# A change to a kernel

A Trainium2 kernel in raw Bass. Each change is traced through the code before it is run; then its result is given, and at the end why.

## The inputs

From the reference program:

~~~python
D_MODEL = 1024
BATCH = 1
SEQ = 256
DEPTH = 2
HEAD_DIM = 64
N_HEADS = 4
MIX_WIDTH = N_HEADS * HEAD_DIM
N_BRANCH = 4
NORM_EPS = 1e-6
MASK_VALUE = -1e30
SB_QBLOCK = 128
RWKV_DECAY_LORA = 64
RWKV_AAA_LORA = 64
RWKV_MV_LORA = 32
RWKV_GATE_LORA = 128
RWKV_GN_EPS = 64e-5
MOBA_BLOCK = 256
MOBA_TOPK = 3
MOBA_QCHUNK = 32
ROPE_THETA = 500000.0
ROPE_DIM = HEAD_DIM // 4
HGRN_CHUNK = 16
D_FF = -(-(8 * D_MODEL) // (3 * 256)) * 256
SB_COLS = 3 * MIX_WIDTH
RWKV_COLS = 3 * MIX_WIDTH + RWKV_DECAY_LORA + RWKV_AAA_LORA + RWKV_GATE_LORA
MOBA_COLS = 3 * MIX_WIDTH
HGRN_COLS = 4 * MIX_WIDTH
SB_OFF = 0
RWKV_OFF = SB_OFF + SB_COLS
MOBA_OFF = RWKV_OFF + RWKV_COLS
HGRN_OFF = MOBA_OFF + MOBA_COLS
GATE_OFF = HGRN_OFF + HGRN_COLS
IN_COLS = GATE_OFF + N_BRANCH * D_MODEL
DEPTH_2 = 1
GRID_W = 64
CTX_LEN = 256
MLA_HEADS = 8
QK_NOPE = 128
QK_ROPE = 64
V_DIM = 128
Q_LORA = 384
KV_LORA = 256
ROPE_BASE = 10000.0
ROPE_PAIRS = QK_ROPE // 4
Q_BLOCK = 128
ML_HEADS = 4
def setup_inputs(seed=0):
    out = dict(first_inputs(seed))
    for name, value in second_inputs(seed + 1).items():
        if name != "x":
            out[name + "_2"] = value
    return out
def setup_inputs(seed=0):
    import zlib
    import numpy as np
    out = dict(_drawn_inputs(seed))
    spreads = {}
    factors = {'rwkv_k_k': 5.491,
     'rwkv_gn_w': 5.96,
     'rwkv_gn_b': 6.034,
     'rwkv_v0': 5.82,
     'hgrn_gn_g': 6.109,
     'final_g': 2.674,
     'ctx_2': 3.308,
     'b_mod_2': 3.99,
     'norm1_2': 8.0,
     'q_norm_2': 8.0,
     'w_uq_2': 3.894,
     'kv_norm_2': 8.0,
     'conv_b_2': 8.0,
     'ml_norm_2': 8.0,
     'ml_skip_2': 8.0,
     'norm2_2': 8.0,
     'final_norm_2': 2.803}
    for name, (base, spread) in spreads.items():
        noise = np.random.default_rng([zlib.crc32(name.encode()), seed]).standard_normal(out[name].shape)
        drawn = base * np.exp(spread * noise) if base else spread * noise
        out[name] = jnp.asarray(drawn.astype(out[name].dtype))
    for name, factor in factors.items():
        out[name] = (out[name] * factor).astype(out[name].dtype)
    return out
~~~

## The kernel

This version passes the check below. Parts that the changes do not touch are left out, as marked.

~~~python
from contextlib import ExitStack
import numpy as np
import concourse.bass as bass
from concourse import mybir
ALU = mybir.AluOpType
ACT = mybir.ActivationFunctionType
F32 = mybir.dt.float32
I32 = mybir.dt.int32
U32 = mybir.dt.uint32
AX = mybir.AxisListType.X
L = 2
DFF = 2816
# ... lines 13 to 20 left out
NSLOT = 3
# ... lines 22 to 24 left out
def constants():
# ... lines 26 to 53 left out
    ch = np.arange(128) % 64
# ... lines 55 to 82 left out
    misc = np.zeros((128, 32), np.float32)
# ... lines 84 to 101 left out
        arrays.append(np.ascontiguousarray(np.concatenate([parts[k] for k in names], 1)))
# ... lines 103 to 121 left out
class Line:
# ... lines 123 to 129 left out
    def mark(self, *names):
        for name in names:
            assert not self.final or self.table[name] == (self.sem, self.n), name
            self.table[name] = (self.sem, self.n)
    def wait_ge(self, *names):
        for name in names:
            if name is None or (not self.final and name not in self.table):
                continue
            self.wait_at(*self.table[name])
# ... lines 139 to 145 left out
    def tt(self, out, x, y, op):
        self.own()
        return self.e.tensor_tensor(out, x, y, op)
    def ts(self, out, x, s1, op0, s2=None, op1=None):
        self.own()
        if s2 is None:
            return self.e.tensor_scalar(out, x, s1, None, op0)
        return self.e.tensor_scalar(out, x, s1, s2, op0, op1)
    def stt(self, out, x, s, y, op0, op1):
        self.own()
        return self.e.scalar_tensor_tensor(out=out, in0=x, scalar=s, in1=y, op0=op0, op1=op1)
# ... lines 157 to 159 left out
    def recip(self, out, x):
        self.own()
        return self.e.reciprocal(out, x)
# ... lines 163 to 168 left out
    def act(self, out, x, f, scale=1.0, bias=None, accum=None):
        self.own()
        kw = {}
        if bias is not None:
            kw["bias"] = bias
        if accum is not None:
            kw["accum_out"] = accum
        return self.e.activation(out, x, f, scale=scale, **kw)
# ... lines 177 to 185 left out
    def then_inc(self, sem, n):
        return self
class Counter:
    def wait_ge(self, sem, value):
        return Counted()
    def matmul(self, *a, **k):
        return Counted()
# ... lines 193 to 213 left out
        for _ in range(n):
# ... lines 215 to 218 left out
def build(nc, a, outs, coff, ooff, ocols):
    with ExitStack() as ctx:
# ... lines 221 to 224 left out
        s_slot = [sem(f"s_slot{i}_landed") for i in range(NSLOT + MORE + LOWER)]
# ... lines 226 to 232 left out
        with nc.sbuf_tensor("high", [128, RLEN], F32) as high:
            pass
        rarena = ctx.enter_context(nc.sbuf_tensor("rarena", [128, RLEN], mybir.dt.float32r))
        banks = [ctx.enter_context(nc.psum_tensor(f"ps{i}", [128, 512], F32)) for i in range(8)]
# ... lines 237 to 278 left out
        misc = lambda i: c("misc")[:, i:i + 1]
        flat = lambda z: z.rearrange("p a b -> p (a b)")
# ... lines 281 to 324 left out
        mark = place["top"]
# ... lines 326 to 356 left out
        R.S = alloc(2, 2, 64)
# ... lines 358 to 455 left out
        E = Space()
        E.h2 = alloc(8, 256)
        E.h2t = halves(flat(E.h2))
        E.xs = alloc(8, 128)
        E.sq = flat(E.xs).rearrange("p (a n) -> p a n", a=4)
        E.lg = alloc(2, 16)
        E.rsc = alloc(2)
        E.aff = alloc(2, 16)
        E.rs = alloc(2, 3)
        E.sr = alloc(2, 4)
        E.gg = alloc(8)
        assert place["top"] <= LOW - LOWER * SLOT
        place["top"] = LOW
        E.bi = alloc(2, 512)
        E.Sm = alloc(2, 512)
        E.hid = alloc(2, 512)
        assert place["top"] <= ARENA - MORE * SLOT
        crow = flat(cc)
        top16 = flat(E.hid)
        E.at = halves(top16[:, 0:512])
        E.mx, E.ixu, E.ixf = (top16[:, 512 + 32 * i:544 + 32 * i] for i in range(3))
        E.SG = halves(low[:, top_2 - 256:top_2 + 768])
        assert coff["e16"][1] >= 768
        E.SGT = flat(E.bi).rearrange("p (a n) -> p a n", a=4)
        E.hT = flat(E.hid).rearrange("p (a n) -> p a n", a=8)
        E.y = flat(E.hid)
        E.g2b, E.fb = flat(E.SG), flat(E.Sm)
        E.ot = halves(flat(x))
        table, slot_of, bank_of = {}, {}, {}
        ps = lambda name: banks[bank_of.get(name, 0)][:, :]
        wslot = lambda name: slots[slot_of.get(name, 0)]
        IN1 = [("hq", 2560, 512, "cccc"), ("hg", 3072, 512, "01cc"), ("sq", 0, 512, "cccc"), ("sv", 512, 256, "01"),
               ("mq", 1792, 512, "cccc"), ("mv", 2304, 256, "01")]
        gate_col = lambda n, ch: 3584 + 1024 * n + 512 * ch
# ... lines 490 to 502 left out
        FJOBS += [("d", (half, kc), k0) for half in range(2) for kc in range(3) for k0 in range(0, 8 if kc < 2 else 6, 4)]
# ... lines 504 to 509 left out
        TJOBS = []
        for nm, c0, w, N in IN2:
# ... lines 512 to 520 left out
        V_ORDER = [1, 0, 3, 2]
# ... lines 522 to 530 left out
        def sync_program(S):
            turn = {"n": 0}
            held, landed = {}, {}
            def load(name, *pieces, at=None):
# ... lines 535 to 538 left out
                S.wait_ge(held.get(i))
                for view, src in pieces:
                    S.e.dma_start(view(slots[i]), src).then_inc(s_slot[i], 16)
# ... lines 542 to 545 left out
            def columns(name, view, k, c0, w):
                load(name, (lambda t: t[:, 0:k * w], view[:, k * c0:k * (c0 + w)]))
# ... lines 548 to 568 left out
            S.e.dma_start(col[:, :], a["cols"]).then_inc(s_first, 16)
            S.e.dma_start(flat(x), a["x"]).then_inc(s_first, 16)
            for l in range(L):
                for c0, w in RP_LOADS:
                    columns(f"{l}w{c0}", a["w_in"][l], 8, c0, w)
                    if l == 0 and c0 == RP_LOADS[0][0]:
                        S.e.dma_start(cst0[:, :], a["cst0"]).then_inc(s_cst0, 16)
                if l == 0:
                    S.e.dma_start(early, a["early"]).then_inc(s_par, 16)
                    S.e.dma_start(late, a["late"]).then_inc(s_par, 16)
# ... lines 579 to 585 left out
                for _ in mods:
# ... lines 587 to 589 left out
                for half in range(2):
                    columns(f"{l}o{half}", a["w_out"][l], 8, 512 * half, 512)
                for j in FJOBS:
                    if j[0] == "f" and j[2] == 0:
                        load(fname(l, j), (lambda t: t, a["w_ffn_up"][l, j[1]]))
                    if j[0] == "d" and j[2] == 0:
                        half, kc = j[1]
                        nk = 8 if kc < 2 else 6
                        load(fname(l, j), (lambda t: t[:, 0:nk * 512],
                                           a["w_ffn_down"][l, half, :, 4096 * kc:4096 * kc + 512 * nk]))
            for nm, c0, w, N in IN2:
                for s0 in range(0, w, 512):
                    columns(f"t{nm}{s0}", a["w_in_2"], 8, c0 + s0, min(512, w - s0))
            for ch in range(2):
                columns(f"uq{ch}", a["w_uq_2"], 3, 768 * ch, 768)
            load("qkblk", (lambda t: t[:, 0:2048], a["qk_blocks"]))
            for ch in range(2):
# ... lines 607 to 628 stand in the diff
            turn = {"m": 0, "p": 0, "f": 0, "w": 0}
            pool = {"m": [0, 1, 2, 3, 4], "p": [5, 6, 7], "f": list(range(8)), "w": list(range(8))}
            freed = {}
            ident, ones = c("ident"), c("ones")
            def take_bank(i, made, release):
                PE.wait_ge(freed.get(i))
                bank_of[made] = i
                freed[i] = release
                return banks[i]
            def take(kind, made, release):
                which = pool[kind]
                turn[kind] += 1
                return take_bank(which[(turn[kind] - 1) % len(which)], made, release)
# ... lines 642 to 652 left out
            def units(l, nm, c0, w, parts):
                wt = halves(wslot(f"{l}w{c0}")[:, 0:8 * w], 8)
# ... lines 655 to 677 left out
            def modulation(l):
                PE.wait_ge("cc")
                for g3 in MOD_PARTS[l]:
                    b = take_bank(5, f"mod{g3}.ps", f"mod{g3}.row")
                    for kq in range(4):
# ... lines 683 to 688 left out
                        ins.then_inc(*PE(f"mod{g3}{kq}.used"))
# ... lines 690 to 697 left out
            def rwkv(l):
# ... lines 699 to 728 left out
                one(b[:, :], c("blk"), flat(R.t1)).then_inc(*PE(f"{l}kn.ps"))
# ... lines 730 to 732 left out
                one(b[:, :], c("blk"), flat(R.t1)).then_inc(*PE(f"{l}bo.ps"))
# ... lines 734 to 791 left out
                for t in range(2):
                    if t:
                        PE.wait_ge(f"{l}S")
# ... lines 795 to 821 left out
                    if t == 0:
# ... lines 823 to 828 left out
                        ins.then_inc(*PE(f"{l}S.ps"))
# ... lines 830 to 837 left out
            def stick(l):
# ... lines 839 to 841 left out
                for pr in range(2):
                    hds = (2 * pr, 2 * pr + 1)
                    bs = {hd: take("m", f"{l}sz{hd}.ps", f"{l}lk{hd}") for hd in hds}
                    for hd in hds:
                        one(bs[hd][:, 0:256], kh(hd)[:, 0:128], qh(hd))
                    for hd in hds:
                        one(bs[hd][:, 256:384], kh(hd)[:, 128:256], qh(hd)[:, 128:256]).then_inc(*PE(f"{l}sz{hd}.ps"))
# ... lines 849 to 852 left out
                for pr in range(2):
                    hds = (2 * pr, 2 * pr + 1)
                    bs = {hd: take("m", f"{l}sa{hd}.ps", f"{l}sa{hd}") for hd in hds}
# ... lines 856 to 878 left out
            def moba(l):
# ... lines 880 to 887 left out
                for pr in range(2):
                    hds = (2 * pr, 2 * pr + 1)
                    PE.wait_ge(f"{l}mqk")
                    bs = {hd: take("m", f"{l}ms{hd}.ps", f"{l}mp{hd}") for hd in hds}
# ... lines 892 to 895 left out
                    for hd in hds:
                        PE.e.matmul(bs[hd][:, 0:128], ident, ng, start=False, stop=False)
                        PE.e.matmul(bs[hd][:, 256:384], ident, ng, start=False, stop=True).then_inc(*PE(f"{l}ms{hd}.ps"))
# ... lines 899 to 915 left out
            def hgrn(l):
                bs = [take("m", f"{l}hs{n}.ps", f"{l}hs{n}") for n in range(2)]
# ... lines 918 to 925 left out
                for lev in range(8):
                    bs = [take("m", f"{l}hl{lev}{n}.ps", f"{l}hl{lev}{n}") for n in range(2)]
# ... lines 928 to 974 left out
            def ffn(l):
                turn["f"], turn["m"] = 0, 4
                for m, j in enumerate(FJOBS):
# ... lines 978 to 997 left out
                    else:
                        half, kc = j[1]
                        k0 = 8 * kc + j[2]
                        if k0 == 0:
                            bs = [take_bank(4 * half + i, f"{l}dn{half}{i}.ps", f"{l}x{4 * half + i}") for i in range(4)]
                        for i in range(4):
# ... lines 1004 to 1009 left out
                            if k0 + kn == 22:
                                ins.then_inc(*PE(f"{l}dn{half}{i}.ps"))
# ... lines 1012 to 1014 left out
            for l in range(L):
                pool["m"], pool["p"] = [0, 1, 2, 3, 4], [5, 6, 7]
                rw = rwkv(l)
                for n, i in enumerate(RP):
                    c0, w = next(z for z in RP_LOADS if z[0] <= 768 + 128 * i)
                    ld = f"{l}w{c0}"
# ... lines 1021 to 1025 left out
                    PE.wait_ge(ld)
# ... lines 1027 to 1053 left out
                for half in range(2):
                    w = halves(wslot(f"{l}o{half}")[:, 0:4096], 8)
                    for m in range(4):
                        i = 4 * half + m
                        PE.wait_ge(f"{l}o{half}")
# ... lines 1059 to 1066 left out
            def columns_of(m, part):
                nm, ld, z, o, n, N, end = TJOBS[m]
# ... lines 1069 to 1118 left out
            for j in range(2):
                PE.wait_ge(f"qp{2 * j + 1}0")
                b = take("m", f"qr{j}.ps", f"qr{j}")
                one(b[:, :], c("arot"), flat(T.qpe[:, 2 * j:2 * j + 2, :])).then_inc(*PE(f"qr{j}.ps"))
# ... lines 1123 to 1173 left out
            def stats():
# ... lines 1175 to 1202 left out
                for y, nm, read in ((1, "bf", "lg"), (0, "bi", "gr")):
                    b = take_bank(7, f"{nm}.ps", read)
                    for d in range(2):
                        order = [0, 1, 2, 3] if d == 0 else V_ORDER
# ... lines 1207 to 1225 left out
                one(b[:, 0:32], c("flip"), flat(T.XT[:, 1, :, :])).then_inc(*PE("gn.ps"))
# ... lines 1227 to 1286 left out
            PE.wait_ge("to0")
            bs = [take_bank(i, f"tx{i}.ps", f"x2{i}") for i in range(4)]
# ... lines 1289 to 1297 left out
            PE.wait_ge("to1")
# ... lines 1299 to 1323 left out
            for hh in range(2):
                for t in range(2):
                    b = take_bank(2 * t + hh, f"h2{t}{hh}.ps", f"h2{t}{hh}")
                    transposes([(b[:, 128 * i:128 * i + 128], E.h2[:, 4 * hh + i, 128 * t:128 * t + 128])
                                for i in range(4)]).then_inc(*PE(f"h2{t}{hh}.ps"))
# ... lines 1329 to 1356 left out
            def residual(t, hh):
                for i in range(4):
                    PE.e.matmul(banks[4 + 2 * t + hh][:, 128 * i:128 * i + 128], x[:, 4 * hh + i, 128 * t:128 * t + 128],
# ... lines 1360 to 1365 left out
            between = {(0, "gate", i): (lambda i=i: first_tokens(i + 2)) for i in range(6)}
            between[0, "gate", 6] = slots_of_tokens
            for z in range(2):
                between[0, "up", 4 + z] = lambda z=z: turned_weights(z)
                between[0, "up", 6 + z] = lambda z=z: row("g2b", 6 + z, z, lambda i: mod[:, 40 + i, 0:1])
                for g_ in range(3):
                    between[g_, "down", z] = lambda g_=g_, z=z: tokens_of(g_ + 1, z)
                between[3, "down", z] = lambda z=z: row("fb", z, z, lambda i: pc("final_norm_2", i))
                for t in range(2):
                    between[1, "gate", 1 + 2 * t + z] = lambda t=t, z=z: residual(t, z)
            def stream(g_, nm, lhs, bs):
                for k in range(8):
                    w = wslot(f"e{g_}{nm}{k}").rearrange("p (e n) -> p e n", e=4)
                    PE.wait_ge(f"e{g_}{nm}{k}", f"xs0{k}" if (g_, nm) == (0, "gate") else None)
                    for ch in range(2):
                        for e_ in range(4):
                            ins = PE.e.matmul(bs[ch][32 * e_:32 * e_ + 32, :], lhs(k, e_),
                                              w[:, e_, 512 * ch:512 * ch + 512], start=k == 0, stop=k == 7)
                    ins.then_inc(*PE(f"e{g_}{nm}{k}.used"))
                    if (g_, nm, k) in between:
# ... lines 1386 to 1394 stand in the diff
                        ins = PE.e.matmul(banks[4 + 2 * t + ch][:, :], E.SGT[:, g_, 128 * t:128 * t + 128],
                                          E.y[:, 512 * ch:512 * ch + 512], start=g_ == 0, stop=g_ == 3)
                        if g_ == 3:
                            ins.then_inc(*PE(f"acc{t}{ch}"))
            for g_ in range(4):
                mine = lambda k, e_: E.xs[:, k, 32 * e_:32 * e_ + 32]
                if g_:
                    PE.wait_ge(f"xg{g_}1")
                bs = [take_bank(ch, f"eg{g_}{ch}.ps", f"eg{g_}{ch}") for ch in range(2)]
                stream(g_, "gate", mine, bs)
                bs = [take_bank(2 + ch, f"eu{g_}{ch}.ps", f"eu{g_}{ch}") for ch in range(2)]
                stream(g_, "up", mine, bs)
                PE.wait_ge(f"eu{g_}1")
                for ch in range(2):
                    b = take_bank(ch, f"et{g_}{ch}.ps", f"et{g_}{ch}")
                    transposes([(b[:, 128 * i:128 * i + 128], E.hid[:, ch, 128 * i:128 * i + 128])
# ... lines 1411 to 1418 stand in the diff
                return A.act(out, z, Copy)
            def squares(name, sq, src, D):
                A.act(sq, src, ACT.Square, scale=float(D) ** -0.5).then_inc(*A(f"{name}.sq"))
            def inverse_root(name, rs, eps=misc(1)):
                A.wait_ge(f"{name}.ss")
                A.act(rs, ps(f"{name}.ss")[:, 0:rs.shape[1]], Ln, bias=eps).then_inc(*A(f"{name}.ln"))
                A.act(rs, rs, Exp, scale=-0.5).then_inc(*A(f"{name}.rs"))
            def evict(l, nm, i, out, f=Copy, scale=1.0, bias=None, name=None):
                A.wait_ge(f"{l}{nm}{i}.ps")
                A.act(out, ps(f"{l}{nm}{i}.ps")[:, 0:256], f, scale=scale, bias=bias).then_inc(
# ... lines 1429 to 1473 left out
            def rwkv(l):
# ... lines 1475 to 1479 left out
                for i in range(2):
                    A.act(R.av[:, i, :], ps(f"{l}av.ps")[:, 256 * i:256 * i + 256], Tanh, scale=0.5,
                          bias=ha0[:, l, i:i + 1]).then_inc(*A())
# ... lines 1483 to 1489 left out
                if l:
                    yield
                    A.wait_ge(f"{l}vg.ps")
                    for i in range(2):
                        A.act(R.vg[:, i, :], ps(f"{l}vg.ps")[:, 256 * i:256 * i + 256], Tanh, scale=0.5,
                              bias=hv0[:, i:i + 1]).then_inc(*A())
# ... lines 1496 to 1520 left out
                A.act(R.st[:, 1, :], R.st[:, 1, :], Ln, scale=1.0 / 64, bias=misc(2)).then_inc(*A())
# ... lines 1522 to 1524 left out
            def stick(l):
# ... lines 1526 to 1531 left out
                A.act(K.az, K.az, Ln, bias=misc(0)).then_inc(*A(f"{l}az"))
# ... lines 1533 to 1555 left out
            def hgrn(l):
                yield from none(9)
                A.wait_ge(f"{l}hvar")
                A.act(H.st[:, 1, :], H.st[:, 1, :], Ln, scale=1.0 / 64, bias=misc(1)).then_inc(*A())
# ... lines 1560 to 1562 left out
            def split(l, m):
                j = FJOBS[m]
                A.wait_ge(fname(l, j), f"{l}s{m - 3}.used" if m > 2 else None)
                high_part(f"{l}sh{m}", F.buf[m % 3][:, 0, 0:fwidth(j)],
                          wslot(fname(l, j))[:, foff(j):foff(j) + fwidth(j)])
            def split2(m):
                nm, ld, z, o, n, N, end = TJOBS[m]
                A.wait_ge(ld, tused(m - 3))
                high_part(f"tsh{m}", tbuf(m)[:, 0, 0:8 * n], wslot(ld)[:, 2048 * z:2048 * z + 8 * n])
            def context(m):
# ... lines 1573 to 1577 left out
                if 26 <= m < 30:
                    for i in (2 * m - 52, 2 * m - 51):
                        A.wait_ge(f"cn.t{i}")
                        A.act(fr(T.hc[:, 0, 0, i, :]), T.ymla[:, i, :], ACT.Identity, bias=mod[:, i, 1:2]).then_inc(
# ... lines 1582 to 1604 left out
            def begin(l, i, name):
                A.wait_ge(name)
                A.act(B.xg[:, i, :], x[:, i, :], Copy, scale=pc(("norm1_g", l), i)).then_inc(*A(f"{l}xg{i}"))
                A.act(B.gates[:, i, :], x[:, i, :], ACT.Square, scale=1.0 / 32).then_inc(*A())
            A.wait_at(s_first, 32)
            for l in range(L):
                if l == 0:
                    for i in range(4, 8):
                        A.act(B.xg[:, i, :], x[:, i, :], Copy, scale=pc(("norm1_g", 0), i)).then_inc(*A(f"0xg{i}"))
# ... lines 1614 to 1630 left out
                if l == 1:
                    A.e.dma_start(flat(T.ctxT), a["ctx"]).then_inc(s_ctx, 16)
# ... lines 1633 to 1636 left out
                for i in range(8):
                    A.wait_ge(f"{l}xo{i}")
                    A.act(fr(F.hh[:, i, :]), x[:, i, :], Copy, scale=pc(("norm2_g", l), i)).then_inc(*A(f"{l}n2.hi{i}"))
# ... lines 1640 to 1652 left out
            for i in range(8):
                A.wait_ge(f"ln.t{i}")
                A.act(fr(T.hc[:, 1, 0, i, :]), T.ymla[:, i, :], ACT.Identity, bias=mod[:, i, 0:1]).then_inc(*A())
                A.act(T.hx[:, i, :], T.ymla[:, i, :], ACT.Identity, bias=mod[:, i, 0:1]).then_inc(*A(f"hx{i}"))
            inverse_root("fin", T.rs1)
            def xm_out(lo):
                for i in (lo, lo + 1):
                    A.wait_ge(f"xm{i}.ps", "gate_rows.used")
# ... lines 1661 to 1685 left out
            for h in range(2):
                A.wait_ge(f"qk{h}.ps")
                A.act(T.qk[:, 4 * h:4 * h + 4, :], v4(ps(f"qk{h}.ps")), Copy, scale=1.0 / 16).then_inc(*A(f"qk{h}"))
# ... lines 1689 to 1732 left out
            def stats():
# ... lines 1734 to 1738 left out
                A.act(s0, s0, Ln, bias=misc(0)[0:64]).then_inc(*A("lsig"))
# ... lines 1740 to 1754 left out
            for i in range(8):
                A.act(T.xs[:, i, :], T.xc[:, i, 256:512], Copy, scale=pc("ml_skip_2", i)).then_inc(*A(f"xs_{i}"))
# ... lines 1757 to 1761 left out
            def cell(d, q):
                for hd in (q, q + 2):
# ... lines 1764 to 1768 left out
                    for s4 in range(4):
                        A.act(T.AE[d, q][:, s4, :], ps(f"mb{d}{hd}.ps")[:, 0:256], ACT.Relu,
                              bias=stat(d, "g", s4)[:, hd:hd + 1]).then_inc(*A())
# ... lines 1772 to 1783 left out
            A.act(T.ss, T.ss, Ln, scale=1.0 / 256, bias=misc(1)).then_inc(*A())
# ... lines 1785 to 1792 left out
            for i in range(8):
                A.wait_ge(f"x2{i}", "gg")
                A.act(E.h2[:, i, :], x[:, i, :], Copy, scale=E.gg[:, i:i + 1]).then_inc(*A(f"z{i}.x"))
            A.wait_ge("tok.ss")
            A.act(E.rsc, ps("tok.ss")[:, 0:2], ACT.Sqrt, scale=1.0 / 1024, bias=misc(1)).then_inc(*A("tok.sqrt"))
# ... lines 1798 to 1800 left out
            for t in range(2):
                for hh in range(2):
                    A.wait_ge("h210.ps" if (t, hh) == (0, 0) else "h201.ps" if t == 0 else "h211.ps")
                    A.act(E.h2t[:, t, 512 * hh:512 * hh + 512], ps(f"h2{t}{hh}.ps"), Copy,
                          scale=E.rsc[:, t:t + 1]).then_inc(*A(f"h2{t}{hh}"))
            def slots_out(i, z):
                return A.act(E.xs[:, i, :], z, ACT.Identity, bias=mod[:, 24 + i, 0:1])
# ... lines 1808 to 1810 left out
            for g_ in range(4):
                A.wait_ge(f"e{g_}gate7.used", "bi2")
                for ch in range(2):
                    A.act(E.hid[:, ch, :], ps(f"eg{g_}{ch}.ps"), ACT.Silu).then_inc(*A(f"eg{g_}{ch}"))
# ... lines 1815 to 1821 left out
                for h in range(2):
                    if g_ < 3:
                        A.wait_ge(f"xg{g_ + 1}{h}.ps")
                        for i in range(4):
                            ins = slots_out(4 * h + i, ps(f"xg{g_ + 1}{h}.ps")[:, 128 * i:128 * i + 128])
                            ins.then_inc(*(A(f"xg{g_ + 1}{h}") if i == 3 else A()))
                    else:
# ... lines 1829 to 1841 stand in the diff
                V.wait_ge(f"{name}.rs")
                for i in range(n):
                    V.stt(dst[:, i, :], src[:, i, :], gcol[:, i:i + 1], rs, mul, mul).then_inc(*V())
                    if shift is not None:
                        V.ts(dst[:, i, :], dst[:, i, :], g2[:, i:i + 1], mul, shift[:, i:i + 1], add).then_inc(*V())
                    V.mark(f"{name}.h{i}")
                V.mark(f"{name}.out")
            def one_plus_inverse(z, name=None):
                V.ts(z, z, 1.0, add).then_inc(*V())
                V.recip(z, z).then_inc(*V(name) if name else V())
# ... lines 1852 to 1858 left out
            def none(n):
                for _ in range(n):
                    yield
            def input_unit(l, nm, i):
                if nm == "hg" and i > 1:
                    hg = B.hg[:, i - 2, :]
                    V.wait_ge(f"{l}hg{i}.th")
                    V.stt(hg, hg, 1.0, ps(f"{l}hg{i}.ps")[:, 0:256], add, mul).then_inc(*V(f"{l}hg{i}.out"))
# ... lines 1867 to 1894 left out
            def rwkv(l):
# ... lines 1896 to 1904 left out
                else:
# ... lines 1906 to 1911 left out
                    V.stt(R.dv, R.vg, 1.0, R.dv, add, mul).then_inc(*V())
                    V.stt(R.v, R.dv, 0.5, R.v, mul, add).then_inc(*V(f"{l}v"))
# ... lines 1914 to 1924 left out
                for i in range(2):
                    V.stt(R.t1[:, i, :], R.r[:, i, :], pc(("rwkv_r_k", l), i), R.k[:, i, :], mul, mul).then_inc(*V())
# ... lines 1927 to 1933 left out
                V.recip(R.em, chk(R.ee)[:, :, :, 0]).then_inc(*V())
                for i in range(2):
                    V.stt(R.AR[:, i, :, 0, :], chk(R.kk)[:, i], -1.0, chk(R.ee)[:, i], mul, mul).then_inc(*V())
# ... lines 1937 to 1970 left out
                for t in range(2):
# ... lines 1972 to 1982 left out
                    if t == 0:
                        V.wait_ge(f"{l}S.ps")
                        for i in range(2):
                            V.ts(R.S[:, 0, i, :], ps(f"{l}S.ps")[:, 64 * i:64 * i + 64], R.ec[:, i, 127:128],
                                 mul).then_inc(*V())
                            V.ts(R.S[:, 1, i, :], R.S[:, 0, i, :], R.em[:, i, 1:2], mul).then_inc(*V())
# ... lines 1989 to 2019 left out
            def moba(l):
# ... lines 2021 to 2027 left out
                for pr in range(2):
# ... lines 2029 to 2035 left out
                    for hd in hds:
                        V.wait_ge(f"{l}mp{hd}")
                        V.recip(M.st[:, hd, :, 0:1], M.st[:, hd, :, 2:3]).then_inc(*V())
# ... lines 2039 to 2087 left out
            def branch(l, n, buf, between=None):
                for mm in range(4):
# ... lines 2090 to 2093 left out
                    if n == 1:
                        V.stt(B.mg[:, two, :], B.mg[:, two, :], 1.0, b, add, mul).then_inc(*V(f"{l}b{n}{mm}"))
                    else:
                        V.stt(B.tm, buf[:, two, :], 1.0, b, add, mul).then_inc(*V(f"{l}b{n}{mm}"))
# ... lines 2098 to 2102 left out
            def split(l, m):
                j = FJOBS[m]
                w_ = fwidth(j)
                V.wait_ge(f"{l}sh{m}", f"{l}s{m - 3}.used" if m > 2 else None)
# ... lines 2107 to 2110 left out
            def split2(m):
                nm, ld, z, o, n, N, end = TJOBS[m]
# ... lines 2113 to 2116 left out
            def context(m):
# ... lines 2118 to 2140 left out
                if 26 <= m < 30:
                    V.wait_ge("cn.rs")
                    for i in (2 * m - 52, 2 * m - 51):
                        V.stt(T.ymla[:, i, :], T.ctxT[:, i, :], gain_c[:, i:i + 1], T.crs, mul, mul).then_inc(
# ... lines 2145 to 2154 left out
            def ffn(l):
# ... lines 2156 to 2174 left out
                for m, j in enumerate(FJOBS):
# ... lines 2176 to 2185 left out
                    if j[0] == "d" and j[1][1] == 2 and j[2] == 4:
                        half = j[1][0]
                        for i in range(4):
                            V.wait_ge(f"{l}dn{half}{i}.ps")
                            xi = x[:, 4 * half + i, :]
                            V.tt(xi, xi, ps(f"{l}dn{half}{i}.ps")[:, 0:256], add).then_inc(*V(f"{l}x{4 * half + i}"))
                            if l == 1:
                                V.stt(fin_sq[:, 4 * half + i, :], xi, z_col[:, 4 * half + i:4 * half + i + 1], xi, mul,
                                      mul).then_inc(*V("z1.sq") if half and i == 3 else V())
# ... lines 2195 to 2210 left out
            for l in range(L):
# ... lines 2212 to 2218 left out
                for n, i in enumerate(RP):
                    V.stt(B.h[:, n, :], x[:, n, :], pc(("norm1_g", l), n), B.rs, mul, mul).then_inc(*V(f"{l}h{n}"))
# ... lines 2221 to 2223 left out
                    V.stt(R.p[:, i, :], R.p[:, i, :], pc(("rwkv_mu", l), i), R.rp[:, i, 1:257], mul, add).then_inc(
# ... lines 2225 to 2262 left out
                for i in range(8):
                    V.wait_ge(f"{l}xo{i}.ps")
                    V.stt(x[:, i, :], ps(f"{l}xo{i}.ps")[:, 0:256], 0.5, x[:, i, :], mul, add).then_inc(*V(f"{l}xo{i}"))
                    V.wait_ge(f"{l}n2.hi{i}")
                    V.stt(fr(F.hl[:, i, :]), x[:, i, :], pc(("norm2_g", l), i), F.hh[:, i, :], mul, sub).then_inc(
# ... lines 2268 to 2276 left out
            for i in range(8):
                V.stt(T.ymla[:, i, :], x[:, i, :], gain_x[:, i:i + 1], T.R, mul, mul).then_inc(*V(f"ln.t{i}"))
# ... lines 2279 to 2283 left out
            def conv(lo, hi_):
                for i in range(lo, hi_):
# ... lines 2286 to 2289 left out
                    for o in range(1, 5):
                        V.stt(d, src(o), pc("conv_w_2", 8 * o + i), d, mul, add).then_inc(*V())
# ... lines 2292 to 2316 left out
            V.wait_ge("ukv1.used")
            V.memset(T.gtp, 0.0).then_inc(*V())
            V.memset(T.onr, 1.0).then_inc(*V("qn.read"))
            def gates2():
                def out(nm, i):
                    if nm == "gm":
# ... lines 2323 to 2325 left out
                        V.stt(T.sgz[:, i, :], T.sgz[:, i, :], 1.0, g, add, mul).then_inc(*V(f"gz{i}"))
                    if nm == "ga":
                        V.wait_ge(f"ga{i}", f"ao{i}")
                        V.stt(T.ymla[:, i, :], T.gtm[:, i % 2, :], 1.0, T.ymla[:, i, :], add, mul).then_inc(*V(f"gy{i}"))
                for nm, c0, o in GATES2:
                    yield from late(4, lambda i, nm=nm, o=o: out(nm, o // 128 + i))
            def heads_of(q):
                st, P = T.ast[q], T.P[q]
                for hd in range(q, 8, 3):
# ... lines 2335 to 2340 left out
                    for t in range(2):
                        V.wait_ge(f"aP{hd}{t}")
                        V.recip(st[:, t, 0:1], st[:, t, 2:3]).then_inc(*V())
# ... lines 2344 to 2347 left out
            def stats():
# ... lines 2349 to 2363 left out
                V.stt(s0, ps("bf.ps")[0:64, :], 0.0, s0, ALU.min, sub).then_inc(*V("lg"))
# ... lines 2365 to 2407 left out
            def cell(d, q):
                AE, dn = T.AE[d, q], T.dn[d, q]
                for hd in (q, q + 2):
# ... lines 2411 to 2419 left out
                    for t in range(2):
# ... lines 2421 to 2424 left out
                        V.stt(dn[:, 0:1], dn[:, 2:3], T.em[:, d, t, hd:hd + 1], b[:, 256:257], big, big).then_inc(*V())
                        V.recip(dn[:, 1:2], dn[:, 0:1]).then_inc(*V())
# ... lines 2427 to 2429 left out
                        else:
                            V.stt(hv, b[:, 0:256], dn[:, 1:2], hv, mul, add).then_inc(*V(f"ch{d}{hd}{t}"))
# ... lines 2432 to 2441 left out
            for i in range(8):
                y = T.yT[:, i, :]
                V.wait_ge(f"xs_{i}")
                V.stt(y, y, pc("ml_norm_2", i), T.xs[:, i, :], mul, add).then_inc(*V())
                V.tt(y, y, T.sgz[:, i, :], mul).then_inc(*V())
                V.stt(y, y, 0.5, T.ymla[:, i, :], mul, add).then_inc(*V(f"yT{i}"))
            V.tt(E.gg, sc2, pc("norm2_2", 0, 8), mul).then_inc(*V("gg"))
            for lo, hi_ in ((0, 4), (4, 5), (5, 6), (6, 7), (7, 8)):
                for i in range(lo, hi_):
                    V.wait_ge(f"tx{i}.ps")
                    V.stt(x[:, i, :], ps(f"tx{i}.ps")[:, 0:256], mod_half[:, i:i + 1], x[:, i, :], mul, add).then_inc(
# ... lines 2453 to 2459 left out
            V.recip(E.rsc, E.rsc).then_inc(*V())
            V.wait_ge("crow")
            for t in range(2):
                V.wait_ge(f"lgt{t}.ps")
                V.stt(E.lg[:, t, :], ps(f"lgt{t}.ps")[:, 0:16], E.rsc[:, t:t + 1], crow, mul, add).then_inc(
# ... lines 2465 to 2470 left out
            V.recip(E.rs[:, :, 0], E.rs[:, :, 2]).then_inc(*V())
# ... lines 2472 to 2495 left out
            V.tt(E.Sm[:, :, 0:128], ps("bx.ps")[:, 0:128].unsqueeze(1).to_broadcast([128, 2, 128]),
                 c("misc")[:, 4:6].unsqueeze(2).to_broadcast([128, 2, 128]), ALU.is_equal).then_inc(*V())
# ... lines 2498 to 2501 left out
            for t in range(2):
                V.ts(E.Sm[:, t, 128:512], ps("bx.ps")[:, 128:512], misc(4 + t), ALU.is_equal).then_inc(*V())
# ... lines 2504 to 2506 left out
                V.tt(E.SG[:, t, :], E.Sm[:, t, :], ps("by.ps"), mul).then_inc(*V())
            V.mark("SG")
            for g_ in range(4):
                V.wait_ge(f"e{g_}up7.used", f"eg{g_}1")
                for ch in range(2):
                    V.tt(E.hid[:, ch, :], E.hid[:, ch, :], ps(f"eu{g_}{ch}.ps"), mul).then_inc(*V(f"eu{g_}{ch}"))
# ... lines 2513 to 2532 stand in the diff
                                         ("v", s_v, vector_program), ("sp", s_out, sync_program)):
                    q = Line(Counter(), s, table, False)
                    q.name = name
                    program(q)
                for name, s, program in (("pe", s_pe, tensor_program), ("sp", s_out, sync_program)):
# ... lines 2538 to 2546 left out
        def _(e):
            start("sp", e, s_out, sync_program)
        @block.scalar
        def _(e):
            start("a", e, s_a, scalar_program)
        @block.vector
        def _(e):
            start("v", e, s_v, vector_program)
        @block.tensor
        def _(e):
# ... lines 2557 to 2572 left out
def column_blocks(v, widths):
    v = np.asarray(v)
    ends = np.cumsum(widths)
    return np.concatenate([rows_on_partitions(v[:, e - w:e], v.shape[0] // 128) for e, w in zip(ends, widths)], 1)
def pack_weights(inputs):
# ... lines 2578 to 2582 left out
    out["w_ffn_up"] = [[np.concatenate([rows_on_partitions(w[nm][l][:, 256 * ch:256 * ch + 256], 8)
                                        for nm in ("w_ffn_gate", "w_ffn_up")], 1) for ch in range(11)] for l in range(L)]
    out["w_ffn_down"] = [[np.concatenate([rows_on_partitions(w["w_ffn_down"][l][1024 * kc:1024 * kc + 1024,
                                                                                512 * half:512 * half + 512],
                                                             8 if kc < 2 else 6) for kc in range(3)], 1)
                          for half in range(2)] for l in range(L)]
# ... lines 2589 to 2591 left out
    w2 = np.concatenate([w2[:, 0:704], w2[:, 640:704], w2[:, 704:]], 1)
    out["w_in_2"] = column_blocks(w2, [256, 128, 256, 128] + 4 * [256] + 6 * [512])
    uq = np.asarray(inputs["w_uq_2"][0]).reshape(384, 2, 4, 192)
    uq = np.concatenate([uq[..., 0:128].reshape(384, 2, 512), uq[..., 128:192].reshape(384, 2, 256)], 2)
    out["w_uq_2"] = column_blocks(uq.reshape(384, 1536), [768, 768])
    out["w_ukv_2"] = column_blocks(inputs["w_ukv_2"][0], [1024, 1024])
    out["w_out_2"] = column_blocks(inputs["w_out_2"][0], [512, 512])
# ... lines 2599 to 2604 stand in the diff
    for l in range(L):
        out[0:64, 256 * l:256 * l + 256] = inputs["rwkv_w2"][l]
        out[64, 256 * l:256 * l + 256] = inputs["rwkv_w0"][l]
        out[64:128, 512 + 256 * l:768 + 256 * l] = inputs["rwkv_a2"][l]
        out[:, 1024 + 256 * l:1280 + 256 * l] = inputs["rwkv_g2"][l]
    out[:, 1536:1600] = rows_on_partitions(inputs["rwkv_v1"][0], 2)
    out[0:32, 1600:1856] = inputs["rwkv_v2"][0]
    return np.ascontiguousarray(np.concatenate([first, out], 1))
def pack_late(inputs):
    out = np.zeros((128, LATE), np.float32)
    out[:, 0:128] = rows_on_partitions(inputs["w_router_2"][0], 8)
    out[0, 128:144] = np.asarray(inputs["b_gate_2"]).reshape(16)
    return out
def pack_gate_rows(v):
    v = np.asarray(v).reshape(24, 32, 1, 4, 16) * np.ones((1, 1, 4, 1, 1), np.float32)
    return np.ascontiguousarray(v.reshape(24, 128, 64).transpose(1, 0, 2).reshape(128, 1536))
def turned_blocks(inputs):
    out = np.zeros((128, 2, 8, 32, 4), np.float32)
    for z, nm in enumerate(("w_qblk_2", "w_kblk_2")):
        v = np.asarray(inputs[nm]).reshape(8, 32, 4, 4)
        for b in range(32):
            out[4 * b:4 * b + 4, z, :, b, :] = v[:, b].transpose(2, 0, 1)
    return np.ascontiguousarray(out.reshape(128, 2048))
# ... lines 2628 to 2665 left out
~~~

## The check

Each version is built for the chip and then run in the instruction-level simulator with its race detector on. The run must end, and the outputs must be finite and agree with the reference within bounds. A version can fail by a data race, a semaphore race, a deadlock, NaN or inf, wrong values, a read of memory that it has not written, or a refusal by the build. The simulator fills memory that was never written with NaN and refuses most reads of bytes that still belong to an earlier tile.

## Change 1, to the kernel above

~~~diff
--- before.py
+++ after.py
@@ -607,22 +607,23 @@
                 columns(f"ukv{ch}", a["w_ukv_2"], 2, 1024 * ch, 1024)
             for nm, c0, o in GATES2:
                 columns(f"t{nm}{o}", a["w_in_2"], 8, c0 + o, 512)
-            for half in range(2):
-                columns(f"to{half}", a["w_out_2"], 8, 512 * half, 512)
-            ring_ = [(turn["n"] + i) % NSLOT for i in range(NSLOT)]
-            order = ring_[:1] + [5, 6, 7, 8] + [3, 4] + [9, 10] + ring_[1:]
+            columns("to0", a["w_out_2"], 8, 0, 512)
+            ring_ = [(turn["n"] + 1 + i) % NSLOT for i in range(NSLOT)]
+            order = [5, 6, 7, 8] + ring_[:1] + [3, 4] + [9, 10] + ring_[1:]
             n = 0
             for g_ in range(4):
                 for nm in ("gate", "up", "down"):
                     for k in range(8):
-                        if n == 1:
+                        if n == 0:
                             S.wait_ge("cells.pe", "cells.v", "cells.a")
+                        if n == 2:
+                            columns("to1", a["w_out_2"], 8, 512, 512)
                         if n == 5:
                             S.wait_ge("yT7", "gates2.pe")
                         load(f"e{g_}{nm}{k}", (lambda t: t, a[f"w_e_{nm}_2"][g_, k]), at=order[n % len(order)])
                         n += 1
             for t in range(2):
-                S.wait_ge(f"out{t}")
+                S.wait_ge(f"out{t}.v", f"out{t}.a")
                 S.e.dma_start(outs[0, 128 * t:128 * t + 128, :], E.ot[:, t, :]).then_inc(s_out, 16)
             S.e.wait_ge(s_out, 32)
         def tensor_program(PE):
@@ -1386,9 +1387,26 @@
                         between[g_, nm, k]()
                     if g_ and nm == "gate" and k == 0:
                         combine(g_ - 1)
-            def combine(g_):
-                for t in range(2):
-                    for ch in range(2):
+            def last_down(bs):
+                for ch in range(2):
+                    for n in range(4):
+                        ld = f"e3down{4 * ch + n}"
+                        w = wslot(ld).rearrange("p (k e n) -> p k e n", k=2, e=4)
+                        PE.wait_ge(ld)
+                        for z in range(2):
+                            k = 2 * n + z
+                            for e_ in range(4):
+                                ins = PE.e.matmul(bs[ch][32 * e_:32 * e_ + 32, :], E.hT[:, k, 32 * e_:32 * e_ + 32],
+                                                  w[:, z, e_, :], start=k == 0, stop=k == 7)
+                        ins.then_inc(*PE(f"{ld}.used"))
+                        if (3, "down", 4 * ch + n) in between:
+                            between[3, "down", 4 * ch + n]()
+                        if ch and n == 1:
+                            combine(3, (0,))
+                combine(3, (1,))
+            def combine(g_, halves_=(0, 1)):
+                for ch in halves_:
+                    for t in range(2):
                         PE.wait_ge(f"y{g_}{ch}", "sgt0", "sgt1")
                         if g_ == 0:
                             take_bank(4 + 2 * t + ch, f"acc{t}{ch}.ps", f"os{t}{ch}")
@@ -1411,8 +1429,10 @@
                                 for i in range(4)]).then_inc(*PE(f"et{g_}{ch}.ps"))
                 PE.wait_ge(f"et{g_}1")
                 bs = [take_bank(2 + ch, f"ed{g_}{ch}.ps", f"y{g_}{ch}") for ch in range(2)]
-                stream(g_, "down", lambda k, e_: E.hT[:, k, 32 * e_:32 * e_ + 32], bs)
-            combine(3)
+                if g_ < 3:
+                    stream(g_, "down", lambda k, e_: E.hT[:, k, 32 * e_:32 * e_ + 32], bs)
+                else:
+                    last_down(bs)
         def scalar_program(A):
             Exp, Ln, Copy, Tanh = ACT.Exp, ACT.Ln, ACT.Copy, ACT.Tanh
             def take_copy(out, z):
@@ -1829,13 +1849,16 @@
                         A.wait_ge(f"fb{h}.ps")
                         take_copy(E.fb[:, 512 * h:512 * h + 512], ps(f"fb{h}.ps")).then_inc(*A(f"fb{h}"))
             A.e.preload_act_table(ACT.Sqrt)
-            for t in range(2):
-                for ch in range(2):
+            for ch in range(2):
+                for t in range(2):
                     A.wait_ge(f"acc{t}{ch}")
                     A.act(flat(E.xs)[:, 512 * ch:512 * ch + 512], banks[4 + 2 * t + ch][:, :], ACT.Square,
                           accum=E.sr[:, t, ch:ch + 1]).then_inc(*A(f"osq{t}{ch}"))
-                A.wait_ge(f"oss{t}")
-                A.act(E.sr[:, t, 3:4], E.sr[:, t, 2:3], ACT.Sqrt, scale=1.0 / 1024, bias=misc(1)).then_inc(*A(f"ort{t}"))
+            A.wait_ge("oss")
+            A.act(E.sr[:, :, 3:4], E.sr[:, :, 2:3], ACT.Sqrt, scale=1.0 / 1024, bias=misc(1)).then_inc(*A("ort"))
+            A.wait_ge("orr")
+            for t in range(2):
+                A.act(E.ot[:, t, 512:1024], E.ot[:, t, 512:1024], Copy, scale=E.sr[:, t, 0:1]).then_inc(*A(f"out{t}.a"))
         def vector_program(V):
             mul, add, sub, big = ALU.mult, ALU.add, ALU.subtract, ALU.max
             def scaled(name, dst, src, n, gcol, rs, g2=None, shift=None):
@@ -2513,20 +2536,22 @@
                 for ch in range(2):
                     V.wait_ge(f"et{g_}{ch}.ps")
                     V.cp(E.hT[:, 4 * ch:4 * ch + 4, :], v4(ps(f"et{g_}{ch}.ps"))).then_inc(*V(f"et{g_}{ch}"))
-                V.wait_ge(f"e{g_}down7.used", "g2b1")
                 for ch in range(2):
+                    V.wait_ge(f"e{g_}down{7 if g_ < 3 else 4 * ch + 3}.used", "g2b1")
                     V.tt(E.y[:, 512 * ch:512 * ch + 512], ps(f"ed{g_}{ch}.ps"),
                          E.g2b[:, 512 * ch:512 * ch + 512], mul).then_inc(*V(f"y{g_}{ch}"))
-            V.wait_ge("fb1")
+                    if g_ == 3:
+                        V.wait_ge("fb1")
+                        o = slice(512 * ch, 512 * ch + 512)
+                        for t in range(2):
+                            V.wait_ge(f"acc{t}{ch}")
+                            V.tt(E.ot[:, t, o], banks[4 + 2 * t + ch][:, :], E.fb[:, o], mul).then_inc(*V())
+            V.wait_ge("osq11")
+            V.tt(E.sr[:, :, 2:3], E.sr[:, :, 0:1], E.sr[:, :, 1:2], add).then_inc(*V("oss"))
+            V.wait_ge("ort")
+            V.recip(E.sr[:, :, 0:1], E.sr[:, :, 3:4]).then_inc(*V("orr"))
             for t in range(2):
-                V.wait_ge(f"osq{t}1")
-                V.tt(E.sr[:, t, 2:3], E.sr[:, t, 0:1], E.sr[:, t, 1:2], add).then_inc(*V(f"oss{t}"))
-                V.wait_ge(f"ort{t}")
-                V.recip(E.sr[:, t, 0:1], E.sr[:, t, 3:4]).then_inc(*V())
-                for ch in range(2):
-                    o = slice(512 * ch, 512 * ch + 512)
-                    V.stt(E.ot[:, t, o], banks[4 + 2 * t + ch][:, :], E.sr[:, t, 0:1], E.fb[:, o], mul, mul).then_inc(*V())
-                V.mark(f"out{t}")
+                V.ts(E.ot[:, t, 0:512], E.ot[:, t, 0:512], E.sr[:, t, 0:1], mul).then_inc(*V(f"out{t}.v"))
         for final in (False, True):
             if not final:
                 for name, s, program in (("pe", s_pe, tensor_program), ("a", s_a, scalar_program),
@@ -2599,6 +2624,9 @@
     for nm in ("gate", "up", "down"):
         v = np.asarray(inputs[f"w_e_{nm}_2"][0]).reshape(4, 4, 8, 128, 1024)
         out[f"w_e_{nm}_2"] = v.transpose(0, 2, 3, 1, 4).reshape(4, 8, 128, 4096)
+        if nm == "down":
+            last = v[3].reshape(4, 4, 2, 128, 2, 512).transpose(4, 1, 3, 2, 0, 5).reshape(8, 128, 4096)
+            out["w_e_down_2"] = np.concatenate([out["w_e_down_2"][:3], last[None]], 0)
     return {n: np.ascontiguousarray(np.asarray(v)) for n, v in out.items()}
 def pack_early(inputs, first):
     out = np.zeros((128, EARLY), np.float32)
~~~

### Trace

1. Hunks in order.
   - Sync: `to1` moves inside the expert loads (n == 2). `ring_` shifts by one, `order` is permuted, and the cells wait moves to n == 0. The output waits become `out{t}.v` and `out{t}.a`.
   - PE: `last_down(bs)` is new for group 3, with hT, banks 2 and 3, and loads `e3down0..7`. `combine` gains `halves_` and goes ch-outer over banks 4..7.
   - PE: the group loop calls `last_down` for g_ = 3.
   - ScalarE: squares go ch-outer, then one `ort` over `E.sr[:, :, 3:4]`, then a scaling of the right half of `E.ot`.
   - VectorE: the `down` wait goes per ch. For g_ = 3, `E.ot` is made from banks 4..7 before the norm. `oss` and `orr` are joint, and the left half of `E.ot` is scaled.
   - Host: group 3 of `w_e_down_2` is repacked.

2. Slot order. Let T be `turn["n"]` after `to0`. Then `to1` takes T % 3, and `ring_` is (T+1, T+2, T) % 3. `order` is 5, 6, 7, 8, T+1, 3, 4, 9, 10, T+2, T, which is 11 entries. n = 0..3 use slots 5..8 behind the cells wait, which now stands at n == 0. n = 4 uses the ring slot T+1. n = 5 and 6 use slots 3 and 4 behind `S.wait_ge("yT7", "gates2.pe")`. Slot T is reused only at n = 10, after `to1` went out at n = 2, so the slot that each wait protects is still the slot protected.

3. Can the later `to1` deadlock? It is issued behind the cells wait and the held wait of its own slot. PE asks for it at `PE.wait_ge("to1")`, after the cells. The yT7 and gates2 waits follow `to1` in sync order and need nothing from it in the printed lines. The held name of `to1`'s slot is in left-out lines. No cycle is visible.

4. Host layout. `v[3]` is (e 4, k 8, p 128, c 1024). Its reshape is (e, n 4, z 2, p, ch 2, 512), and `transpose(4, 1, 3, 2, 0, 5)` gives (ch, n, p, z, e, 512). The leading 8 is 4·ch + n. A row of 4096 is (z, e, 512), which matches `"p (k e n) -> p k e n", k=2, e=4`. PE uses k = 2n + z, running 0..7 with start at 0 and stop at 7. The weights are right.

5. `last_down` by hand. With ch = 0, loads 0..3 read hT k = 0..7 into bank 2, and `e3down3.used` marks the end. With ch = 1, n = 0 reads `E.hT[:, 0..1]` and n = 1 reads `E.hT[:, 2..3]`, then `combine(3, (0,))` runs. n = 2 and 3 read k = 4..7. So hT is read in full a second time after `e3down3.used`.

6. Does anything overwrite hT during that second pass? The declarations are `E.hT = flat(E.hid).rearrange("p (a n) -> p a n", a=8)` and `E.y = flat(E.hid)`. Both are the same 1024 columns, and hT block k occupies columns 128k to 128k + 127. VectorE at g_ = 3, ch = 0 waits on `e{g_}down{7 if g_ < 3 else 4 * ch + 3}.used`, which is `e3down3.used`, plus `g2b1`. It then writes `E.y[:, 0:512]`, which is hT blocks 0..3.

7. Test for a covering edge. PE reads blocks 0 and 1 under `e3down4` and blocks 2 and 3 under `e3down5`, both after the `e3down3` increment in PE order. The VectorE write waits for nothing later than `e3down3.used`. In the other direction, PE waits for `y30` only in `combine(3, (0,))`, after n = 1. PE's waits in between are `PE.wait_ge(ld)`, for DMA landings, and whatever `row("fb", ...)` would add. That row runs only at 4·ch + n = 0 and 1, before `e3down3`. The reads of blocks 0..3 in the second pass and the `y30` write are therefore unordered. Before the change, the wait on `e3down7.used` covered every hT read. This follows to the failure: a write-after-read conflict between VectorE and PE, on every schedule. If the write came first, the ch = 1 product would also be wrong.

8. Is the ch = 1 write safe? It waits on `e3down7.used` and covers blocks 4..7, whose last read is n = 3. It is ordered. The fault is only in the left half.

9. The combine reads for half 0: PE waits `y30` before reading `E.y[:, 0:512]`, so that read is ordered. In group 0 the new ch-outer order still takes each bank before its `start=True` matmul. Residuals come later, at gate steps 1..4 of group 1.

10. Banks 4..7 at the end. ScalarE waits `acc{t}{ch}` and squares `banks[4 + 2 * t + ch]`. VectorE waits the same `acc{t}{ch}` (and `fb1`) and reads the same bank for `E.ot`. No wait orders one read after the other. Formerly VectorE waited for `osq{t}1` and `ort{t}`. The Trainium skill's PSUM page states that a ScalarE read together with a VectorE read of one bank and quadrant raises `PSUM_COLLISION` and mostly returns wrong data. This is a second unordered pair of the bank-conflict kind. Whether the detector flags read against read is not shown.

11. Is writing `E.ot` over x early a hazard? x is read by PE in `residual`, all in group 1. VectorE writes after `acc00`, `acc10`, `acc01` and `acc11`, which follow those matmuls. The Trainium skill's TensorE page says matmuls complete in program order. This closes.

12. The tail. `oss` follows `osq11`, so all four sums are in `E.sr`. `ort` writes column 3 and `recip` writes column 0. ScalarE then scales columns 512..1023 after `orr`, which follows every VectorE write of `E.ot`. VectorE scales 0..511 after its own mark. The halves are disjoint, both names are marked, and sync waits for both. Operands are [128, 2, 1] in SBUF and match. The algebra is right, since the row scale commutes with the `fb` product.

13. Could PE and VectorE wait on each other at the end? VectorE needs `fb1` (row issued at step 1 of the last down), `acc00` and `acc10` (after n = 1 of ch = 1), then `e3down7.used`, then `acc01`. PE needs `y30`, then `y31`. No cycle.

14. Weighing. The certain fault is step 7: `E.y[:, 0:512]` is written over `E.hT[:, 0:4]` while the second half of the last down product still reads it. It is met before the shared reads of banks 4 and 6 in step 10, which lie in the same class. Slot order, layout, tail and waits hold. The forecast is a data race.

Verdict before the run: it fails with a data race (chance of passing: 4 in 100).

### Result

The version failed with a data race.

~~~text
RaceCondition: Single-core race (core 0)
READ(high) without proper synchronization with prior op WRITE(high) which is DVE instruction #1204, but this READ is only synchronized with DVE instructions through #1203.
Prior Instruction I-5398 : DVE TensorTensor wait:S[s_v_results]>=1203 out=[dt.float32@high_set+2048:[[27776, 128], [1, 512]]] in=[dt.float32@ps2_set:[[512, 128], [1, 512]], dt.float32@low_set+2304:[[15456, 128], [1, 512]]] op=AluOpType.mult  update:S[s_v_results]++1
Current Instruction I-13659 :  PE Matmult wait:S[s_slot1_landed]>=720 out=[dt.float32@ps3_set:[[512, 32], [1, 512]]] in=[dt.float32@ring_set+4096:[[12288, 128], [1, 512]], dt.float32@high_set+2048:[[27776, 128], [1, 32]]] start_tensor_calc=True stop_tensor_calc=False tile_size=(128, 32) tile_position=(0, 0) 
  Fi
~~~

## Trying a fix

Step 7 found it: DVE #1204 (`ps2` product) writes `y30` over `E.hT`; PE's `e3down4` matmul into `ps3` reads it, synchronized only through #1203. The repair waits for `e3down5.used`, the last read of blocks 0..3. Step 10's unordered bank reads are mended through `osq{t}{ch}`.

~~~diff
--- before.py
+++ after.py
@@ -2538,5 +2538,5 @@
                     V.cp(E.hT[:, 4 * ch:4 * ch + 4, :], v4(ps(f"et{g_}{ch}.ps"))).then_inc(*V(f"et{g_}{ch}"))
                 for ch in range(2):
-                    V.wait_ge(f"e{g_}down{7 if g_ < 3 else 4 * ch + 3}.used", "g2b1")
+                    V.wait_ge(f"e{g_}down{7 if g_ < 3 else 5 + 2 * ch}.used", "g2b1")
                     V.tt(E.y[:, 512 * ch:512 * ch + 512], ps(f"ed{g_}{ch}.ps"),
                          E.g2b[:, 512 * ch:512 * ch + 512], mul).then_inc(*V(f"y{g_}{ch}"))
@@ -2545,5 +2545,5 @@
                         o = slice(512 * ch, 512 * ch + 512)
                         for t in range(2):
-                            V.wait_ge(f"acc{t}{ch}")
+                            V.wait_ge(f"osq{t}{ch}")
                             V.tt(E.ot[:, t, o], banks[4 + 2 * t + ch][:, :], E.fb[:, o], mul).then_inc(*V())
             V.wait_ge("osq11")
~~~

`e3down5.used` follows every read of hT blocks 0..3 and is incremented before `combine(3, (0,))` waits for `y30`, so it adds no cycle. `e3down7.used` still guards the right half. `osq{t}{ch}` follows `acc{t}{ch}` and ScalarE's bank read, and ScalarE needs nothing from VectorE before `oss`. No counts or space change. The remaining risk is a fault hidden in the new tail or in left-out waits, which looks small. Chance of passing: 88 in 100.

The patched version passed the check.

The run confirms the two new waits together, not the `osq{t}{ch}` hunk alone; the patched version was not run on a chip. The patch cures the fault. It gives up the overlap of the `y30` product with `e3down4` and `e3down5`. "ScalarE needs nothing from VectorE before `oss`" holds for direct waits alone: `acc{t}{ch}` itself follows `y3{ch}`.

## Why change 1 failed

Before the change, `e3down7.used` gave it to both halves of `E.y`.

A chip would be exposed as well: the Trainium skill's architecture page calls unsynchronized concurrent access to the same memory a real hazard, and the ch 1 product could use y values. Not run on a chip.

The trace in hindsight. The forecast was right. Steps 5 to 7 decided it, and they hold. The message settles step 7 on bytes, banks and engines. It does not reach step 10's second fault, the VectorE and ScalarE reads of banks 4..7 both released by `acc{t}{ch}`. The patched version does not have it, since all four products wait for `osq{t}{ch}`. Whether the detector flags two reads stays open, because no run kept that pair with the first fault gone. Step 3 rested partly on left-out held names; the patched version kept that order of loads and ran to the end. Step 7 did not need the unseen body of `row`, which is called only before `e3down3` in that pass. Step 12 says too much where `orr` "follows every VectorE write of `E.ot`": it follows the four products, while the two scalings of the left half come after it. Its conclusion stands, because ScalarE scales only the right half.

To carry over. When a product is split into passes so that its first half can be used early, check whether the early result is written over an operand that the later pass still reads, and whether each shortened wait still covers that operand's last read.
